# A change to a kernel

A Trainium2 kernel in Tile. Each change is traced through the code before it is run; then its result is given, and at the end why.

## The inputs

From the reference program:

~~~python
D_MODEL = 1024
BATCH = 1
SEQ = 512
DEPTH = 1
DEC_BATCH = 1
DEC_SEQ = 256
PAST_LEN = 128
DA_HEADS = 4
DA_HEAD_DIM = 64
DA_V_DIM = 2 * DA_HEAD_DIM
DA_WIDTH = DA_HEADS * DA_V_DIM
Q_BLOCK = 128
T5_BUCKETS = 32
T5_MAX_DIST = 128
GRID_W = 64
NA_HEADS = 8
NA_HEAD_DIM = 64
NA_WIDTH = NA_HEADS * NA_HEAD_DIM
NA_ROWS_MAX = 8
NA_COLS = 16
SPLIT_SIZES = (
    DA_HEADS * 2 * DA_HEAD_DIM,
    DA_HEADS * 2 * DA_HEAD_DIM,
    DA_WIDTH,
    DA_WIDTH,
    NA_WIDTH,
    NA_WIDTH,
    NA_WIDTH,
    NA_WIDTH,
    2 * D_MODEL,
)
IN_WIDTH = 4 * DA_WIDTH + 4 * NA_WIDTH + 2 * D_MODEL
NORM_EPS = 1e-6
SUBLN_EPS = 1e-5
kernel_name = "gated_diffattn_natten_encoder"
_drawn_inputs = setup_inputs
def setup_inputs(seed: int = 0) -> dict:
    key = jax.random.key(seed)
    ks = jax.random.split(key, 15)
    def nrm(k, shape, scale):
        return jax.random.normal(k, shape, jnp.float32) * scale
    return {
        "x_prompt": nrm(ks[0], (BATCH, SEQ, D_MODEL), 1.0),
        "x_sample": nrm(ks[1], (DEC_BATCH, DEC_SEQ, D_MODEL), 1.0),
        "t5_rel_bias": nrm(ks[2], (T5_BUCKETS, DA_HEADS), 0.5),
        "pre_norm_w": 1.0 + nrm(ks[3], (DEPTH, D_MODEL), 0.05),
        "post_norm_w": 1.0 + nrm(ks[4], (DEPTH, D_MODEL), 0.05),
        "w_in": nrm(ks[5], (DEPTH, D_MODEL, IN_WIDTH), D_MODEL ** -0.5),
        "lambda_q1": nrm(ks[6], (DEPTH, DA_HEAD_DIM), 0.1),
        "lambda_k1": nrm(ks[7], (DEPTH, DA_HEAD_DIM), 0.1),
        "lambda_q2": nrm(ks[8], (DEPTH, DA_HEAD_DIM), 0.1),
        "lambda_k2": nrm(ks[9], (DEPTH, DA_HEAD_DIM), 0.1),
        "subln_w": 1.0 + nrm(ks[10], (DEPTH, DA_V_DIM), 0.05),
        "na_rpb": nrm(ks[11], (DEPTH, NA_HEADS, 2 * NA_ROWS_MAX - 1, 2 * NA_COLS - 1), 0.5),
        "w_o_diff": nrm(ks[12], (DEPTH, DA_WIDTH, D_MODEL), DA_WIDTH ** -0.5),
        "w_o_na": nrm(ks[13], (DEPTH, NA_WIDTH, D_MODEL), NA_WIDTH ** -0.5),
        "w_out": nrm(ks[14], (DEPTH, D_MODEL, D_MODEL), D_MODEL ** -0.5),
    }
def setup_inputs(seed=0):
    import zlib
    import numpy as np
    out = dict(_drawn_inputs(seed))
    spreads = {}
    factors = {'lambda_q1': 3.009, 'lambda_k2': 8.0}
    for name, (base, spread) in spreads.items():
        noise = np.random.default_rng([zlib.crc32(name.encode()), seed]).standard_normal(out[name].shape)
        drawn = base * np.exp(spread * noise) if base else spread * noise
        out[name] = jnp.asarray(drawn.astype(out[name].dtype))
    for name, factor in factors.items():
        out[name] = (out[name] * factor).astype(out[name].dtype)
    return out
~~~

## The kernel

This version passes the check below.

~~~python
from contextlib import ExitStack
import numpy as np
import concourse.bass as bass
import concourse.tile as tile
from concourse import mybir
from concourse.bass_utils import run_bass_kernel_spmd
from concourse.masks import make_identity
F32 = mybir.dt.float32
F32R = mybir.dt.float32r
BF16 = mybir.dt.bfloat16
AF = mybir.ActivationFunctionType
ALU = mybir.AluOpType
P = 128
D = 1024
KT = 8
NP, NS = 512, 256
NT = NP + NS
TT = NT // P
HN = NT // 2
MASKED = -1.0e30
WARM = 9
LAT = dict(st=6.5, tv=2.0, vo=7.0, ss=2.0, s2=4.0, ks=9.0)
def _bucket(rel):
    n = abs(rel)
    b = n if n < 8 else 8 + sum(n >= s for s in (12, 16, 23, 32, 46, 64, 91))
    return b + (16 if rel > 0 else 0)
def _bias_tables(t5, rpb):
    def grid(shape):
        return [a.reshape(-1) for a in np.indices(shape)]
    a = []
    for rows, far in ((8, 48), (4, 32)):
        cq, rq = (x[:, None] for x in grid((P // rows, rows)))
        j, rk = grid((64 + far, rows))
        rel = (rk - rq) * 64 + j - far - cq
        a.append(np.moveaxis(t5[np.vectorize(_bucket)(rel)], -1, 0))
    b = np.full((8, P, 4, 256), MASKED, np.float32)
    def put(kind, own, dr, dc):
        for h in range(8):
            b[h, :, kind][own] = rpb[h][dr[own] + 7, dc[own] + 15]
    def wide(q, k):
        return np.broadcast_arrays(*[x[:, None] for x in q], *[x[None, :] for x in k])
    ci, rq, cj, rk = wide(grid((16, 8)), grid((32, 8)))
    put(0, (cj >= ci) & (cj < ci + 16), rk - rq, cj - ci - 8)
    e, ci, rq, f, cj, rk = wide(grid((2, 8, 8)), grid((2, 16, 8)))
    put(1, e == f, rk - rq, cj + 48 * f - ci - 56 * e)
    for t in range(2):
        ci, rq, cj, rk = wide(grid((32, 4)), grid((64, 4)))
        ci = ci + 32 * t
        start = np.clip(ci - 8, 0, 48)
        put(2 + t, (cj >= start) & (cj < start + 16), rk - rq, cj - ci)
    b = b.reshape(4, 2, P, 4, 256).transpose(0, 2, 3, 1, 4)
    return np.concatenate(a, axis=2), b.reshape(4, P, 2048)
def _ap(t, off, dims):
    return bass.AP(tensor=t.tensor, offset=t.offset + off, ap=[t.ap[0]] + dims)
def encoder(ctx, tc, xT, x_p, x_s, wv, wt, wo, wout, pre_w, post_w, subln, biasA, biasB,
            lams, y_p, y_s):
    nc = tc.nc
    strict = [False]
    class Engine:
        def __init__(self, e):
            self.e = e
        def __getattr__(self, name):
            def call(*a, **k):
                x = getattr(self.e, name)(*a, **k)
                return tc.keep_in_program_order(x) if strict[0] else x
            return call
    vec, act, pol = Engine(nc.vector), Engine(nc.scalar), Engine(nc.gpsimd)
    def mm(*a, **k):
        return tc.keep_in_program_order(nc.tensor.matmul(*a, **k))
    def transpose(*a):
        return tc.keep_in_program_order(nc.tensor.transpose(*a))
    def pool(name, stack=ctx, side="left", **kw):
        return stack.enter_context(tc.tile_pool(name=name, side=side, **kw))
    const = pool("const", bufs=1)
    wpool = pool("wpool", bufs=3)
    hT_ctx = ctx.enter_context(ExitStack())
    hpool = pool("hpool", hT_ctx, bufs=1)
    vB_ctx = ctx.enter_context(ExitStack())
    vBpool = pool("vBpool", vB_ctx, bufs=1)
    vA_ctx = ctx.enter_context(ExitStack())
    vApool = pool("vApool", vA_ctx, bufs=1)
    dps = pool("dps", bufs=4, space=bass.MemoryType.PSUM)
    sps = pool("sps", bufs=2, space=bass.MemoryType.PSUM)
    tps = pool("tps", bufs=2, space=bass.MemoryType.PSUM)
    dpool = pool("dram", bufs=1, space=bass.MemoryType.DRAM)
    def dense_tile(nm):
        return dps.tile([P, 512], F32, tag="d", name=nm)
    def sc_tile(nm):
        return sps.tile([P, 512], F32, tag="s", name=nm)
    def tp_tile(nm):
        return tps.tile([P, 512], F32, tag="t", name=nm)
    prew = const.tile([P, KT], F32, name="prew")
    nc.sync.dma_start(prew, pre_w)
    st = ctx.enter_context(ExitStack())
    spool = pool("start", st, side="right", bufs=1)
    warm = spool.tile([P, 512], BF16, name="warm")
    vec.memset(warm, 0.0)
    warm_ps = tp_tile("warm_ps")
    for _ in range(WARM):
        mm(warm_ps, warm[:, 0:P], warm, start=True, stop=True)
    warm_s = const.tile([P, 1], F32, name="warm_s")
    act.copy(warm_s, warm[:, 0:1])
    ident = const.tile([P, P], F32, name="ident")
    make_identity(nc, ident)
    mhalf = const.tile([P, TT], F32, name="mhalf")
    vec.memset(mhalf, -0.5)
    def load_raw(src, nm):
        raw = wpool.tile([P, 512], F32, tag="raw", bufs=6, name=nm)
        nc.sync.dma_start(raw, src)
        return raw
    def split(raw, nm, dst=None, bufs=3):
        hi = (dst or wpool).tile([P, 512], F32R, tag="hi", bufs=bufs, name=nm + "h")
        lo = (dst or wpool).tile([P, 512], F32R, tag="lo", bufs=bufs, name=nm + "l")
        split_to(hi, lo, raw)
        return hi, lo
    def load_w(src, nm, dst=None, bufs=3):
        return split(load_raw(src, nm), nm, dst, bufs)
    def split_to(hi, lo, src):
        act.copy(hi, src)
        vec.tensor_tensor(lo, src, hi.bitcast(F32), ALU.subtract)
    def tok_rows(xp, xs, j):
        if j < 4:
            return bass.AP(tensor=xp.tensor, offset=xp.offset + 16 * j * D,
                           ap=[[D, 16], [64 * D, 8], [1, D]])
        return bass.AP(tensor=xs.tensor, offset=xs.offset + 32 * (j - 4) * D,
                       ap=[[D, 32], [64 * D, 4], [1, D]])
    xk = [spool.tile([P, NT], F32, name=f"x{k}") for k in range(KT)]
    def sp_dma(*a):
        tc.keep_in_program_order(nc.sync.dma_start(*a))
    def start_loads(k):
        first = slice(0, NT if k else NT // 2)
        sp_dma(xk[k][:, first], xT[:, k, first])
        raws[k] = wpool.tile([P, 512], F32, tag="raw", bufs=6, name=f"wv{k}")
        sp_dma(raws[k], wv[k])
        if k == 0:
            sp_dma(xk[k][:, NT // 2:], xT[:, k, NT // 2:])
    raws = {}
    for k in range(4):
        start_loads(k)
    vA = [vApool.tile([P, 512], F32, name=f"vA{j}") for j in range(TT)]
    vB = [vBpool.tile([P, 512], F32, name=f"vB{j}") for j in range(TT)]
    acc = spool.tile([P, NT], F32, name="acc")
    ones = const.tile([P, P], F32, name="ones")
    vec.memset(ones, 1.0)
    rstd = const.tile([P, TT], F32, name="rstd")
    xp_hl = []
    def h_pair(tag, nm, n=NT):
        return (hpool.tile([P, n], F32R, tag="h" + tag, name="h" + nm),
                hpool.tile([P, n], F32R, tag="l" + tag, name="l" + nm))
    def xprep(k):
        hi, lo = h_pair(f"{k}", f"p{k}")
        xp_hl.append((hi, lo))
        n = NT if k else NT // 2
        for f in [slice(a, a + n) for a in range(0, NT, n)]:
            act.activation(hi[:, f], xk[k][:, f], AF.Copy, scale=prew[:, k:k + 1])
            vec.scalar_tensor_tensor(lo[:, f], xk[k][:, f], prew[:, k:k + 1],
                                           hi[:, f].bitcast(F32), ALU.mult, ALU.subtract)
    def v_psum(nm):
        return [dense_tile(f"{nm}d{i}") for i in range(4)] + [sc_tile(f"{nm}s{i}") for i in range(2)]
    def n_mms(out, xh, xl, whi, wlo, first, last, by_part=False):
        terms = ((xh, whi, first, False), (xh, wlo, False, False), (xl, whi, False, last))
        todo = [(j, o, t) for j, o in out for t in range(3)]
        for j, o, t in sorted(todo, key=lambda x: x[2]) if by_part else todo:
            x, w, a, z = terms[t]
            mm(o, x[:, j * P:(j + 1) * P], w, start=a, stop=z)
    def squares(k):
        o = acc if k == 0 else spool.tile([P, NT], F32, tag="sq", bufs=2, name=f"sq{k}")
        act.activation(o, xk[k], AF.Square)
        if k:
            vec.tensor_tensor(acc, acc, o, ALU.add)
    def rstd_rows():
        rp = [tp_tile("rp0"), tp_tile("rp1")]
        for j in range(TT):
            mm(rp[1][:, NS + j:NS + j + 1], acc[:, j * P:(j + 1) * P], ones[:, 0:1],
               start=True, stop=True)
        ms = spool.tile([P, TT], F32, name="ms")
        vec.tensor_scalar(ms, rp[1][:, NS:NS + TT], 1.0 / D, 1e-6, ALU.mult, ALU.add)
        pol.tensor_tensor(rstd, ms, mhalf, ALU.pow)
        diag = spool.tile([P, TT, P], F32, tag="ty", bufs=4, name="diag")
        vec.tensor_tensor(
            diag, _ap(ident, 0, [[0, TT], [1, P]]), _ap(rstd, 0, [[1, TT], [0, P]]), ALU.mult)
        for j in range(TT):
            mm(rp[j // 4][:, (j % 4) * P:(j % 4 + 1) * P], ones, diag[:, j],
               start=True, stop=True)
        vec.tensor_copy(rb[:, 0:NP], rp[0])
        vec.tensor_copy(rb[:, NP:NT], rp[1][:, 0:NS])
    va_ps = v_psum("va")
    rb = spool.tile([P, NT], F32, name="rb")
    xprep(0)
    for k in range(KT):
        w = split(raws[k], f"wv{k}")
        if k + 4 < KT:
            start_loads(k + 4)
        if k == 0:
            squares(0)
        for q in (1, 2) if k == 0 else (k + 2,):
            if q < KT:
                xprep(q)
                squares(q)
        if k == 4:
            sub8 = const.tile([P, 1], F32, name="sub8")
            nc.sync.dma_start(sub8, subln)
            lv = spool.tile([P, 4, 64], F32, name="lv")
            nc.sync.dma_start(lv, bass.AP(tensor=lams.tensor, offset=lams.offset,
                                          ap=[[0, P], [64, 4], [1, 64]]))
        n_mms(list(enumerate(va_ps)), *xp_hl[k], *w, k == 0, k == KT - 1, k < 2)
        if k == 5:
            rstd_rows()
    def v_out(dst, ps):
        for j in range(TT):
            if j % 2:
                vec.tensor_scalar(dst[j], ps[j], rstd[:, j:j + 1], None, ALU.mult)
            else:
                act.activation(dst[j], ps[j], AF.Copy, scale=rstd[:, j:j + 1])
    w = load_w(wv[KT], "wv8")
    v_out(vA, va_ps)
    X, Y, Z = [None] * KT, [None] * 4, [None] * 4
    N1, N2 = slice(0, HN), slice(HN, NT)
    def sub(eng, o, a, b):
        eng.tensor_tensor(o, a, b, ALU.subtract)
    tys = [None] * 4
    def new_split(d, i, nm, src):
        d[i] = h_pair(f"{nm}{i}", f"{nm}{i}_", src.shape[1])
        split_to(*d[i], src)
    def h_diffs(k):
        ha, hb = xk[k], xk[k + 4]
        ty = tys[k] = spool.tile([P, NT], F32, tag="ty", bufs=4, name=f"ty{k}")
        vec.scalar_tensor_tensor(ha, ha, prew[:, k:k + 1], rb, ALU.mult, ALU.mult)
        sub(vec, ty[:, N1], ha[:, N2], ha[:, N1])
        vec.scalar_tensor_tensor(hb, hb, prew[:, k + 4:k + 5], rb, ALU.mult, ALU.mult)
        sub(vec, ty[:, N2], hb[:, N2], ty[:, N1])
        new_split(Y, k, "y", ty)
    def h_first(k):
        X[k] = h_pair(f"{k}", f"{k}_")
        split_to(*[t[:, N1] for t in X[k]], xk[k][:, N1])
    def h_lower(k):
        new_split(X, k + 4, "", xk[k + 4])
    def h_across(k):
        tz = spool.tile([P, HN], F32, tag="tz", bufs=2, name=f"tz{k}")
        sub(vec, tz, xk[k + 4][:, N2], xk[k][:, N2])
        new_split(Z, k, "z", tz)
    def h_last(k):
        t4 = xk[k][:, N2]
        sub(vec, t4, xk[k + 4][:, N1], tys[k][:, N2])
        split_to(*[t[:, N2] for t in X[k]], t4)
    vec.tensor_scalar(sub8, sub8, 0.8, None, ALU.mult)
    vb_ps = [dense_tile("vbd0"), dense_tile("vbd1"), sc_tile("vbs0"), sc_tile("vbs1"),
             tp_tile("vbt0"), tp_tile("vbt1")]
    ks = (0, 4, 1, 5, 2, 6, 3, 7)
    for n, k in enumerate(ks):
        n_mms(list(enumerate(vb_ps)), *xp_hl[k], *w, n == 0, n == KT - 1)
        if n + 1 < KT:
            w = load_w(wv[KT + ks[n + 1]], f"wv{KT + ks[n + 1]}")
        if k < 4:
            h_diffs(k)
        else:
            h_first(k - 4)
    v_out(vB, vb_ps)
    def blocks(X, Y, Z):
        return {
            "B11": lambda k: [t[:, N1] for t in X[k]], "T4": lambda k: [t[:, N2] for t in X[k]],
            "B21": lambda k: [t[:, N1] for t in X[k + 4]],
            "B22": lambda k: [t[:, N2] for t in X[k + 4]],
            "T1": lambda k: [t[:, N1] for t in Y[k]], "T2": lambda k: [t[:, N2] for t in Y[k]],
            "T3": lambda k: Z[k],
        }
    hblk = blocks(X, Y, Z)
    lsum = const.tile([P, 2], F32, name="lsum")
    for i in range(2):
        vec.tensor_tensor(lv[:, 2 * i], lv[:, 2 * i], lv[:, 2 * i + 1], ALU.mult)
        vec.tensor_reduce(lsum[:, i:i + 1], lv[:, 2 * i], mybir.AxisListType.X, ALU.add)
    act.activation(lsum, lsum, AF.Exp)
    nlam = const.tile([P, 1], F32, name="nlam")
    vec.tensor_tensor(nlam, lsum[:, 1:2], lsum[:, 0:1], ALU.subtract)
    vec.tensor_scalar(nlam, nlam, 0.2, None, ALU.subtract)
    zd = [dpool.tile([P, NT], F32, name=f"zd{k}") for k in range(KT)]
    od = [dpool.tile([P, NT], F32, name=f"od{k}") for k in range(KT)]
    gd = [dpool.tile([P, NT], F32, name=f"gd{k}") for k in range(2 * KT)]
    rows_of = (slice(0, 64), slice(64, P))
    def stack_tiles(nm):
        return tuple(stk.tile([P, NT], F32R, tag="stk", name=nm + a) for a in "hl")
    def make_q(ts, src, n):
        hi, lo = ts[0][:, n], ts[1][:, n]
        act.activation(hi, src, AF.Copy, scale=0.125)
        vec.scalar_tensor_tensor(lo, src, 0.125, hi.bitcast(F32), ALU.mult, ALU.subtract)
    def make_k(ts, src, n):
        split_to(ts[0][:, n], ts[1][:, n], src)
    def score_mms(outs, q, k, qsl, ksl):
        for a, b, first, last in ((0, 0, True, False), (0, 1, False, False), (1, 0, False, True)):
            for m, o in enumerate(outs):
                mm(o, qsl(q[a][rows_of[m]]), ksl(k[b][rows_of[m]]), start=first, stop=last)
    def w_blocks(ia, ib, nm):
        a1, a2, b1, b2 = [load_raw(wt[n, :, s * 512:(s + 1) * 512], f"{nm}{n}{s}")
                          for n in (ia, ib) for s in range(2)]
        s1, s2, s4 = [wpool.tile([P, 512], F32, tag="sum", name=f"{nm}s{i}") for i in (1, 2, 4)]
        vec.tensor_tensor(s1, b1, b2, ALU.add)
        vec.tensor_tensor(s2, s1, a1, ALU.subtract)
        vec.tensor_tensor(b1, a1, b1, ALU.subtract)
        vec.tensor_tensor(s4, a2, s2, ALU.subtract)
        return {"A11": a1, "A12": a2, "A22": b2, "S1": s1, "S2": s2, "S3": b1, "S4": s4}
    def product(ps, w, h, first, nm):
        whi, wlo = split(w, nm)
        more = dict(skip_group_check=not first)
        for k in range(4):
            wh, wl = whi[:, k * P:(k + 1) * P], wlo[:, k * P:(k + 1) * P]
            rh, rl = hblk[h](k)
            mm(ps, wh, rh, start=first and k == 0, stop=False, **more)
            mm(ps, wh, rl, start=False, stop=False, **more)
            mm(ps, wl, rh, start=False, stop=k == 3, **more)
            yield 0.49
    held = []
    def pair(ia, ib, nm, use):
        w = w_blocks(ia, ib, nm)
        def bank(i):
            return dense_tile(f"{nm}x{i}")[:, 0:HN]
        def so_far(t, x):
            m = cpool.tile([P, HN], F32, tag=t, name=f"{nm}{t}")
            act.copy(m, x)
            return m
        def add(o, x):
            vec.tensor_tensor(o, o, x, ALU.add)
        x1 = bank(1)
        yield from product(x1, w["A11"], "B11", True, nm + "p1")
        m1 = so_far("m1", x1)
        if held:
            yield from held.pop()()
        x3 = bank(3)
        yield from product(x3, w["S1"], "T1", True, nm + "p5")
        m5 = so_far("m5", x3)
        yield from product(x1, w["S2"], "T2", False, nm + "p6")
        u2 = so_far("u2", x1)
        x2 = bank(2)
        yield from product(x2, w["A12"], "B21", True, nm + "p2")
        add(m1, x2)
        use(0, 0, m1)
        yield from product(x1, w["S3"], "T3", False, nm + "p7")
        add(m5, x1)
        use(1, 1, m5)
        yield from product(x3, w["S4"], "B22", False, nm + "p3")
        add(u2, x3)
        use(0, 1, u2)
        def tail():
            yield from product(x1, w["A22"], "T4", False, nm + "p4")
            yield from use(1, 0, x1) or ()
        held.append(tail)
    halves = (N1, N2)
    def qk_pair(kind, i, ia):
        nm = f"{kind}{i}"
        made = []
        def use(tile_, half, src):
            if not made:
                made.extend(stack_tiles(f"{a}{nm}") for a in "qk")
            qs, ks = made
            (make_k if tile_ else make_q)(ks if tile_ else qs, src, halves[half])
            if (tile_, half) == (1, 0):
                val[kind + "q", i], val[kind + "k", i] = qs, ks
                return [(kind + "k", i)]
        yield from pair(ia, ia + 1, nm, use)
    def spill_pair(ia, ib, da, db, nm):
        gate = nm[0] == "g"
        def use(tile_, half, src):
            t = src
            if (tile_, half) == (1, 0):
                t = cpool.tile([P, HN], F32, tag="c21", bufs=1, name=f"{nm}c21")
            if gate:
                act.activation(t, src, AF.Tanh, scale=0.5)
            elif t is not src:
                act.copy(t, src)
            src = t
            nc.sync.dma_start((db if tile_ else da)[:, halves[half]], src)
        yield from pair(ia, ib, nm, use)
    def bias_table(kind, n):
        src = (biasA if kind == "A" else biasB)[n]
        t = tabpool.tile([P, 2048], F32, tag="tab", name=f"tab{kind}{n}")
        nc.sync.dma_start(t[:, 0:src.shape[1]], src)
        val["tab" + kind, n] = t
    def a_bias(h, gi, i):
        t = val["tabA", h]
        off, rows, far, cols = ((0, 8, 48, 16), (896, 4, 32, 32))[gi]
        a = off + (far - cols * i) * rows
        return t[:, a:a + 64 * rows].rearrange("p (c r) -> p c r", r=rows)
    def a_group(h, t0, nq, rows, gi):
        nk = nq * P
        x = {}
        key = ("A", h, t0)
        def banks(i):
            nm = f"{h}_{t0}_{i}"
            both = [sc_tile(f"sc{nm}{m}") for m in range(2)]
            for n in range(512 // nk):
                f = slice(n * nk, (n + 1) * nk)
                q0 = t0 + (i + n) * P
                x["sc", i + n] = [sc[:, f] for sc in both]
                score_mms(x["sc", i + n], val["Aq", h], val["Ak", h],
                          lambda t: t[:, q0:q0 + P], lambda t: t[:, t0:t0 + nk])
        def scores(i):
            if nk == 512 or i == 0:
                banks(i)
                for n in range(512 // nk):
                    soft(i + n)
                return (512 // nk) * 3.4 * nk / 2400
            return 0.0
        def soft(i):
            nm = f"{h}_{t0}_{i}"
            b = a_bias(h, gi, i)
            if i == 0:
                x["linv"] = small.tile([P, 4, 2], F32, tag="linv", name=f"linv{h}_{t0}")
                x["ss"] = small.tile([P, 4], F32, tag="ss", name=f"ss{h}_{t0}")
            linv = x["linv"]
            pm = []
            st_ = small.tile([P, 4], F32, tag="st", name=f"st{nm}")
            for m, sc in enumerate(x["sc", i]):
                p = ppool.tile([P, 512], F32, tag="p", name=f"p{nm}{m}")
                vec.tensor_tensor_reduce(
                    out=p[:, 0:nk].rearrange("p (c r) -> p c r", r=rows),
                    in0=sc.rearrange("p (c r) -> p c r", r=rows), in1=b, scale=-1.0,
                    scalar=3.0e38, op0=ALU.add, op1=ALU.min, accum_out=st_[:, m:m + 1])
                act.activation(p[:, 0:nk], p[:, 0:nk], AF.Exp, bias=st_[:, m:m + 1],
                                     scale=-1.0, accum_out=st_[:, 2 + m:3 + m])
                pm.append(p)
            vec.reciprocal(linv[:, i], st_[:, 2:4])
            cf = small.tile([P, 1], F32, tag="cf", name=f"cf{nm}")
            vec.tensor_scalar(cf, linv[:, i, 1:2], st_[:, 2:3], nlam, ALU.mult, ALU.mult)
            vec.scalar_tensor_tensor(pm[0][:, 0:nk], pm[1][:, 0:nk], cf, pm[0][:, 0:nk],
                                           ALU.mult, ALU.add)
            x["p", i] = pm[0]
        def turn(i):
            nm = f"{h}_{t0}_{i}"
            pt = tp_tile(f"pt{nm}")
            for k in range(nq):
                transpose(pt[:, k * P:(k + 1) * P], x["p", i][:, k * P:(k + 1) * P], ident)
            pT = ptpool.tile([P, 512], F32, tag="pT", name=f"pT{nm}")
            act.copy(pT[:, 0:nk], pt[:, 0:nk])
            x["t", i] = pT
            return nq * 0.109
        def pv(i):
            nm = f"{h}_{t0}_{i}"
            if i == 0:
                x["o"] = (tp_tile if t0 == 0 else sc_tile)(f"o{h}_{t0}")
            o = x["o"][:, i * P:(i + 1) * P]
            for k in range(nq):
                mm(o, x["t", i][:, k * P:(k + 1) * P], vA[t0 // P + k][:, h * P:(h + 1) * P],
                   start=k == 0, stop=k == nq - 1)
            jk = ppool.tile([P, P], F32, tag="jk", bufs=3, name=f"jk{nm}")
            act.activation(jk, o, AF.Square, scale=x["linv"][:, i, 0:1],
                                 accum_out=x["ss"][:, i:i + 1])
            if i == nq - 1:
                norm()
            return nq * 0.218
        def norm():
            nm = f"{h}_{t0}"
            fr = small.tile([P, 4], F32, tag="fr", name=f"fr{nm}")
            vec.tensor_scalar(fr[:, 0:nq], x["ss"][:, 0:nq], 1.0 / 128.0, 1e-5,
                                    ALU.mult, ALU.add)
            pol.tensor_tensor(fr[:, 0:nq], fr[:, 0:nq], mhalf[:, 0:nq], ALU.pow)
            vec.tensor_tensor(fr[:, 0:nq], fr[:, 0:nq], x["linv"][:, 0:nq, 0], ALU.mult)
            on = ppool.tile([P, 512], F32, tag="p", name=f"on{nm}")
            for i in range(nq):
                act.activation(on[:, i * P:(i + 1) * P], x["o"][:, i * P:(i + 1) * P],
                                     AF.Copy, scale=fr[:, i:i + 1])
            x["on"] = on
        def out():
            nm = f"{h}_{t0}"
            ot = tp_tile(f"ot{nm}")
            for i in range(nq):
                transpose(ot[:, i * P:(i + 1) * P], x["on"][:, i * P:(i + 1) * P], ident)
            uf = ppool.tile([P, 512], F32, tag="p", name=f"uf{nm}")
            act.activation(uf[:, 0:nk], ot[:, 0:nk], AF.Copy, scale=sub8)
            nc.sync.dma_start(od[h][:, t0:t0 + nk], uf[:, 0:nk])
            return nq * 0.109
        s = {}
        for i in range(nq):
            deps = [(("Ak", h), LAT["ks"])] + ([(key + ("s", i - 1), LAT["ss"])] if i else [])
            s["s", i] = (key + ("s", i), deps, lambda i=i: scores(i))
            s["t", i] = (key + ("t", i), [(key + ("s", i), LAT["st"])], lambda i=i: turn(i))
            s["v", i] = (key + ("v", i), [(key + ("t", i), LAT["tv"])], lambda i=i: pv(i))
        s["o"] = (key + ("o",), [(key + ("v", nq - 1), LAT["vo"])], out)
        return s
    def a_head(h):
        p, q = a_group(h, 0, 4, 8, 0), a_group(h, NP, 2, 4, 1)
        q["s", 0][1].append((p["s", 3][0], 3.0))
        order = [p["s", 0], p["s", 1], p["s", 2], p["t", 0], p["s", 3], p["v", 0], p["t", 1],
                 q["s", 0], p["v", 1], p["t", 2], q["s", 1], p["v", 2], p["t", 3], p["v", 3],
                 q["t", 0], q["v", 0], q["t", 1], q["v", 1]]
        return order, [p["o"], q["o"]]
    def b_pair(pr):
        x = {}
        key = ("B", pr)
        def shape(i):
            if i < 3:
                return (lambda t: t[:, 64 + i * P:64 + (i + 1) * P],
                        lambda t: t[:, i * P:(i + 2) * P],
                        lambda t: t[:, 64 + i * P:64 + (i + 1) * P], (i, i + 1), 0)
            if i == 3:
                return (lambda t: t, lambda t: _ap(t, 0, [[384, 2], [1, 128]]),
                        lambda t: _ap(t, 0, [[448, 2], [1, 64]]), (0, 3), 1)
            return (lambda t: t[:, NP + (i - 4) * P:NP + (i - 3) * P],
                    lambda t: t[:, NP:NT],
                    lambda t: t[:, (i - 4) * P:(i - 3) * P], (4, 5), i - 2)
        def scores(i):
            both = [sc_tile(f"bs{pr}_{i}{hh}") for hh in range(2)]
            for n in range(2):
                f = slice(n * 256, (n + 1) * 256)
                qs, ks = val["Bq", pr], val["Bk", pr]
                qsl, ksl, _, _, _ = shape(i + n)
                if i + n == 3:
                    qe = []
                    for a in range(2):
                        e = stk.tile([P, P], F32R, tag="qe", bufs=2, name=f"qe{pr}_{a}")
                        vec.tensor_copy(e.rearrange("p (a c) -> p a c", a=2),
                                              _ap(qs[a].bitcast(F32), 0, [[448, 2], [1, 64]]))
                        qe.append(e)
                    qs = qe
                score_mms([sc[:, f] for sc in both], qs, ks, qsl, ksl)
            for n in range(2):
                soft(i + n, [sc[:, n * 256:(n + 1) * 256] for sc in both])
            return 0.82
        def soft(i, sc):
            nm = f"{pr}_{i}"
            bt = shape(i)[4]
            p = ppool.tile([P, 512], F32, tag="p", name=f"bp{nm}")
            st_ = small.tile([P, 4], F32, tag="st", name=f"bst{nm}")
            for hh in range(2):
                f = slice(hh * 256, (hh + 1) * 256)
                vec.tensor_tensor_reduce(
                    out=p[:, f], in0=sc[hh], in1=val["tabB", pr][:, bt * 512 + hh * 256:bt * 512 + (hh + 1) * 256], scale=-1.0, scalar=3.0e38,
                    op0=ALU.add, op1=ALU.min, accum_out=st_[:, hh:hh + 1])
                act.activation(p[:, f], p[:, f], AF.Exp, bias=st_[:, hh:hh + 1], scale=-1.0,
                                     accum_out=st_[:, 2 + hh:3 + hh])
            li = small.tile([P, 2], F32, tag="li", name=f"bli{nm}")
            vec.reciprocal(li, st_[:, 2:4])
            for hh in range(2):
                f = slice(hh * 256, (hh + 1) * 256)
                vec.tensor_scalar(p[:, f], p[:, f], li[:, hh:hh + 1], None, ALU.mult)
            x["p", i] = p
        def turn(i):
            nm = f"{pr}_{i}"
            pt = tp_tile(f"bpt{nm}")
            for k in range(4):
                transpose(pt[:, k * P:(k + 1) * P], x["p", i][:, k * P:(k + 1) * P], ident)
            pT = ptpool.tile([P, 512], F32, tag="pT", name=f"bpT{nm}")
            act.copy(pT, pt)
            x["t", i] = pT
            return 0.44
        def pv(i):
            nm = f"{pr}_{i}"
            _, _, osl, vts, _ = shape(i)
            if i in (0, 4):
                x["o"] = tp_tile(f"ob{nm}")
            o_p, pT = x["o"], x["t", i]
            for hh in range(2):
                h = 2 * pr + hh
                for k in range(2):
                    mm(osl(o_p[hh * 64:(hh + 1) * 64]), vB[vts[k]][:, h * 64:(h + 1) * 64],
                       pT[:, (2 * hh + k) * P:(2 * hh + k + 1) * P], start=k == 0, stop=k == 1)
            if i in (3, 5):
                t0, n = (0, NP) if i == 3 else (NP, NS)
                uf = ppool.tile([P, 512], F32, tag="p", name=f"buf{nm}")
                act.copy(uf[:, 0:n], o_p[:, 0:n])
                nc.sync.dma_start(od[4 + pr][:, t0:t0 + n], uf[:, 0:n])
            return 0.88
        s = {}
        first = 0.0 if pr else 2.0
        for i in range(6):
            if i % 2 == 0:
                deps = [(("Bk", pr), LAT["ks"])] + ([(key + ("s", i - 2), LAT["s2"])] if i else [])
                s["s", i] = (key + ("s", i), deps, lambda i=i: scores(i))
            more = [(key + ("t", 2), 2.2)] if i == 3 else []
            s["t", i] = (key + ("t", i),
                         [(key + ("s", i & 6), LAT["st"] + (1.5 if i & 1 else first))] + more,
                         lambda i=i: turn(i))
            s["v", i] = (key + ("v", i), [(key + ("t", i | 1), LAT["tv"])], lambda i=i: pv(i))
        s["s", 4][1].append((key + ("t", 1), LAT["tv"]))
        return [s[a, i] for a, i in (("s", 0), ("s", 2), ("t", 0), ("t", 1), ("s", 4), ("v", 0),
                                     ("v", 1), ("t", 2), ("t", 3), ("v", 2), ("v", 3), ("t", 4),
                                     ("t", 5), ("v", 4), ("v", 5))]
    val, ended = {}, {}
    def weave(dense, steps):
        now, dense_left = 0.0, True
        steps = list(steps)
        while steps or dense_left:
            if steps:
                name, deps, emit = steps[0]
                known = all(d in ended for d, _ in deps)
                ready = max([ended[d] + lat for d, lat in deps], default=0.0) if known else None
                if known and (ready <= now or not dense_left):
                    now = max(now, ready) + emit()
                    ended[name] = now
                    steps.pop(0)
                    continue
            try:
                got = next(dense)
                if isinstance(got, tuple):
                    ended[got] = now
                else:
                    now += got
            except StopIteration:
                dense_left = False
    def dense_work():
        fill = [(2 + 6 * i, 5 + 6 * i, zd[2 * i], zd[2 * i + 1], f"z{i}") for i in range(4)]
        gate = [(24 + 2 * c, 25 + 2 * c, gd[2 * c], gd[2 * c + 1], f"g{c}") for c in range(KT)]
        fill = [fill[0], gate[0], fill[1], gate[1], fill[2], gate[2], fill[3]] + gate[3:]
        per = (2, 1, 1, 1, 1, 1, 1, 1)
        for n in range(8):
            yield from qk_pair("AB"[n // 4], n % 4, 3 * n)
            for _ in range(per[n]):
                yield from spill_pair(*fill.pop(0))
        for f in fill:
            yield from spill_pair(*f)
        yield from held.pop()()
    def bias_step(kind, n):
        def emit():
            bias_table(kind, n)
            return 0.0
        return ((kind, "bias", n), [], emit)
    steps = [bias_step("A", 0)]
    late = []
    for h in range(4):
        ah, outs_ = a_head(h)
        ah.insert(1, bias_step("A", h + 1) if h < 3 else bias_step("B", 0))
        ah[1:1] = late
        late = outs_
        steps += ah
    for pr in range(4):
        bp = b_pair(pr)
        if pr < 3:
            bp.insert(2, bias_step("B", pr + 1))
        bp[2:2] = late
        late = []
        steps += bp
    dense = dense_work()
    for _ in range(4):
        next(dense)
    for rest in (h_lower, h_across, h_last):
        for k in range(4):
            rest(k)
    st.close()
    com = ctx.enter_context(ExitStack())
    cpool = pool("cpool", com, side="right", bufs=2)
    stk = pool("stk", com, side="right", bufs=8)
    ppool = pool("ppool", com, side="right", bufs=5)
    ptpool = pool("ptpool", com, side="right", bufs=2)
    small = pool("small", com, side="right", bufs=4)
    tabpool = pool("tabpool", com, side="right", bufs=2)
    weave(dense, steps)
    vA_ctx.close()
    vB_ctx.close()
    com.close()
    p4 = ctx.enter_context(ExitStack())
    u = []
    for k in reversed(range(KT)):
        up = pool(f"u{k}", p4, side="right", bufs=1)
        u.insert(0, tuple(up.tile([P, NT], F32R, name=f"u{a}{k}") for a in "hl"))
        if k == 6:
            tzpool = pool("tzpool", p4, side="right", bufs=1)
    gpool = pool("gpool", p4, side="right", bufs=5)
    zpool = pool("zpool", p4, side="right", bufs=2)
    more = ExitStack()
    ztmp = pool("ztmp", more, side="right", bufs=2)
    gates = {}
    def load_gate(c, s):
        g = gates[c, s] = gpool.tile([P, NT], F32, tag="g", name=f"gt{c}{s}")
        nc.sync.dma_start(g, gd[2 * c + s])
    cs = (0, 4, 1, 5, 2, 6, 3, 7)
    order = [(c, s) for s in range(2) for c in cs[:3]] + [(c, s) for c in cs[3:] for s in range(2)]
    raw_o, split_o, y_ps = {}, {}, {}
    def o_raw(n):
        if n < len(order):
            c, s = order[n]
            raw_o[n] = load_raw(wo[c, :, s * 512:(s + 1) * 512], f"wo{c}{s}")
    def o_split(n):
        split_o[n] = split(raw_o.pop(n), "wo%d%d" % order[n])
    for n in range(3):
        o_raw(n)
    o_split(0)
    def u_prep(k):
        zp = zpool if k % 2 or k > 3 else ztmp
        zt = zp.tile([P, NT], F32, tag="zt", name=f"zt{k}")
        ot = zp.tile([P, NT], F32, tag="ot", name=f"ot{k}")
        nc.sync.dma_start(zt, zd[k])
        nc.sync.dma_start(ot, od[k])
        act.activation(zt, zt, AF.Silu)
        vec.tensor_tensor(zt, zt, ot, ALU.mult)
        act.activation(u[k][0], zt, AF.Copy, scale=0.5)
        vec.scalar_tensor_tensor(u[k][1], zt, 0.5, u[k][0].bitcast(F32), ALU.mult, ALU.subtract)
    for k in range(4):
        u_prep(k)
    for n in range(5):
        load_gate(*order[n])
    more.close()
    hT_ctx.close()
    mpool = pool("mpool", bufs=1)
    xpool = pool("xpool", bufs=1)
    MX, MY, MZ = [None] * KT, [None] * 4, [None] * 4
    part = {}
    def m_pair(nm, n=NT):
        return (mpool.tile([P, n], F32R, name="mh" + nm), mpool.tile([P, n], F32R, name="ml" + nm))
    def m_split(pr, f, src):
        split_to(pr[0][:, f], pr[1][:, f], src)
    def merge_first(c, m):
        k = c % 4
        if c < 4:
            MX[k], MY[k] = m_pair(f"x{k}"), m_pair(f"y{k}")
            ty = zpool.tile([P, NT], F32, tag="ot", name=f"mty{k}")
            m_split(MX[k], N1, m[:, N1])
            sub(vec, ty[:, N1], m[:, N2], m[:, N1])
            m_split(MY[k], N1, ty[:, N1])
            part[k] = m, ty
            return
        ha, ty = part[k]
        MX[c], MZ[k] = m_pair(f"x{c}"), m_pair(f"z{k}", HN)
        sub(vec, ty[:, N2], m[:, N2], ty[:, N1])
        tz = tzpool.tile([P, HN], F32, tag="tz", bufs=1, name=f"mtz{k}")
        if k < 3:
            merge_diffs(pol, ha, ty, tz, m)
        m_split(MY[k], N2, ty[:, N2])
        part[k] = ha, ty, tz, m
    def merge_diffs(eng, ha, ty, tz, m):
        sub(eng, tz, m[:, N2], ha[:, N2])
        sub(eng, ha[:, N2], m[:, N1], ty[:, N2])
    def merge_x(k):
        m_split(MX[k + 4], slice(0, NT), part[k][3])
    def merge_last(k):
        ha, ty, tz, m = part[k]
        if k == 3:
            merge_diffs(vec, ha, ty, tz, m)
        m_split(MZ[k], slice(0, HN), tz)
        m_split(MX[k], N2, ha[:, N2])
    def rb_tile(src, nm, where):
        t = where.tile([P, 512], F32, tag="rb", bufs=4, name=nm)
        nc.sync.dma_start(t, src)
        return t
    def x_right(k, where):
        return [rb_tile(wout[q + k, 1], f"wx{k}{q}", where) for q in (0, 4)]
    def x_sum(k):
        S.append(xpool.tile([P, 512], F32, tag="sum", bufs=4, name=f"xs{k}"))
        pol.tensor_tensor(S[k], *x_right(k, xpool), ALU.add)
    A11, A12, A21, A22, S = [], [], [], [], []
    def gate_mults(n):
        c, s = order[n]
        g = gates[c, s]
        for i, y in enumerate(y_ps.pop(n)):
            vec.scalar_tensor_tensor(g[:, halves[i]], g[:, halves[i]], 1.0, y, ALU.add, ALU.mult)
        if s:
            mf = zpool.tile([P, NT], F32, tag="zt", name=f"mf{c}")
            vec.tensor_tensor(mf, gates[c, 0], gates[c, 1], ALU.add)
            return c, mf
    ws = {}
    def x_split(prod, k, src, *where):
        nm = f"x{prod}{k}"
        if where:
            t = ws[prod, k] = [w[0].tile([P, 512], F32R, tag=w[1], bufs=w[2], name=nm + a)
                               for w, a in zip(where, "hl")]
            split_to(*t, src)
        else:
            ws[prod, k] = split(src, nm)
    pending = None
    gates_at = {4: (5,), 5: (6, 7), 6: (8, 9)}
    gates_at.update({n: (n + 2, n + 3) for n in range(8, 13, 2)})
    for n, (c, s) in enumerate(order):
        if n == 12:
            strict[0] = True
        bank = (dense_tile, sc_tile, dense_tile)[n % 3]
        ps = y_ps[n] = [bank(f"y{c}{s}{i}")[:, 0:HN] for i in range(2)]
        whi, wlo = split_o.pop(n)
        for k in range(4):
            wh, wl = whi[:, k * P:(k + 1) * P], wlo[:, k * P:(k + 1) * P]
            uh, ul = u[4 * s + k]
            for w_, r_, a, z in ((wh, uh, k == 0, False), (wh, ul, False, False),
                                 (wl, uh, False, k == 3)):
                for i in range(2):
                    mm(ps[i], w_, r_[:, halves[i]], start=a, stop=z)
        o_raw(n + 3)
        if n + 1 < len(order):
            o_split(n + 1)
        if n < 2:
            for k in (4 + 2 * n, 5 + 2 * n):
                u_prep(k)
        merged = gate_mults(n - 1) if n else None
        for i in gates_at.get(n, ()):
            load_gate(*order[i])
        if pending is not None:
            merge_last(pending)
            pending = None
        if merged:
            merge_first(*merged)
            if merged[0] >= 4:
                pending = merged[0] - 4
                merge_x(pending)
        if 6 <= n < 10:
            x_sum(n - 6)
        if n in (11, 12):
            for t, a in zip(x_right(n - 11, xpool), (A21, A22)):
                a.append(t)
        if n == 13:
            A11 += [load_raw(wout[k, 0], f"wx{k}a") for k in range(4)]
        if n == 14:
            x_split(1, 0, A11[0])
            x_split(1, 1, A11[1], (wpool, "sum", 3), (wpool, "sum", 3))
        if n == 15:
            x_split(1, 2, A11[2])
    mblk = blocks(MX, MY, MZ)
    def x_mms(x, prod, blk, k, i, first=False, f=slice(0, 512)):
        sh, sl = [a[:, i * P:(i + 1) * P] for a in mblk[blk](k)]
        w = ws[prod, k]
        more = dict(skip_group_check=not first)
        mm(x[:, f], sh, w[0][:, f], start=first and k == 0, stop=False, **more)
        mm(x[:, f], sh, w[1][:, f], start=False, stop=False, **more)
        mm(x[:, f], sl, w[0][:, f], start=False, stop=k == 3, **more)
    def x_product(xs, prod, blk, first=False, steps=None):
        for k, i in steps or [(k, i) for k in range(4) for i in range(3)]:
            x_mms(xs[i], prod, blk, k, i, first)
    x1 = [tp_tile("o1t0"), tp_tile("o1t1"), sc_tile("o1s")]
    x3 = [sc_tile("o3s"), dense_tile("o3d0"), dense_tile("o3d1")]
    c, mf = gate_mults(15)
    x_split(1, 3, A11[3])
    x_product(x1, 1, "B11", True)
    x_split(5, 0, S[0])
    merge_first(c, mf)
    x_split(5, 1, S[1])
    merge_x(3)
    merge_last(3)
    p4.close()
    fpool = pool("fpool", side="right", bufs=1)
    kpool = pool("kpool", side="right", bufs=1)
    xrpool = pool("xrpool", side="right", bufs=1)
    for k in (2, 3):
        for t, a in zip(x_right(k, fpool), (A21, A22)):
            a.append(t)
    A12 += [load_raw(wout[4 + k, 0], f"wx{k}c") for k in range(4)]
    postb = kpool.tile([P, D], F32, name="postb")
    nc.sync.dma_start(postb, bass.AP(tensor=post_w.tensor, offset=post_w.offset,
                                     ap=[[0, P], [1, D]]))
    sq = kpool.tile([P, TT, 3], F32, name="sq")
    vec.memset(sq, 1e-6)
    rs = kpool.tile([P, TT], F32, name="rs")
    m1, m5, u2, y4 = [[kpool.tile([P, 512], F32, name=f"{nm}_{i}") for i in range(3)]
                      for nm in ("m1", "m5", "u2", "y4")]
    yt = [(m1[j], y4[j]) if j < 3 else (u2[j - 3], m5[j - 3]) for j in range(TT)]
    def so_far(m, xs):
        for i in range(3):
            act.copy(m[i], xs[i])
    def add(o, x):
        vec.tensor_tensor(o, o, x, ALU.add)
    def use(b, t, src, last=False, tiles=range(3)):
        for i in tiles:
            j = i + 3 * t
            jk = fpool.tile([P, 512], F32, tag="jk", bufs=2, name=f"jk{b}{j}")
            act.activation(jk, src[i], AF.Square, scale=1.0 / 32.0, accum_out=sq[:, j, b:b + 1])
        for i in tiles:
            j = i + 3 * t
            if last:
                root(j)
            vec.tensor_tensor(yt[j][b], src[i], postb[:, b * 512:(b + 1) * 512], ALU.mult)
    def root(j):
        r = rs[:, j:j + 1]
        vec.tensor_reduce(r, sq[:, j], mybir.AxisListType.X, ALU.add)
        pol.tensor_tensor(r, r, mhalf[:, 0:1], ALU.pow)
    def finish(j):
        rows = tok_rows(y_p, y_s, j)
        for s, y in enumerate(yt[j]):
            vec.scalar_tensor_tensor(y, y, rs[:, j:j + 1], xr[j][:, s * 512:s * 512 + 512],
                                     ALU.mult, ALU.add)
            (act if s and j == 2 else nc.sync).dma_start(
                bass.AP(tensor=rows.tensor, offset=rows.offset + s * 512,
                        ap=list(rows.ap[:2]) + [[1, 512]]), y)
    def s2(k):
        pol.tensor_tensor(S[k], S[k], A11[k], ALU.subtract)
    def s4(k):
        pol.tensor_tensor(S[k], A12[k], S[k], ALU.subtract)
    s2(0)
    s2(1)
    x_split(5, 2, S[2])
    s2(2)
    so_far(m1, x1)
    x_split(5, 3, S[3])
    s2(3)
    x_product(x3, 5, "T1", True)
    for k in range(4):
        pol.tensor_tensor(A21[k], A11[k], A21[k], ALU.subtract)
    for k in range(4):
        x_split(6, k, S[k])
        s4(k)
        if k == 1:
            so_far(m5, x3)
    x_product(x1, 6, "T2")
    for k in range(4):
        x_split(3, k, S[k])
        if k == 1:
            so_far(u2, x1)
    x_product(x3, 3, "B22")
    for k in range(4):
        x_split(4, k, A22[k], (kpool, "x4h", 4), (xpool, "sum", 4))
        x_split(7, k, A21[k])
        if k == 1:
            for i in range(3):
                add(u2[i], x3[i])
    x_product(x1, 7, "T3")
    xr = [None] * TT
    for j in (3, 4, 5, 0, 1, 2):
        xr[j] = xrpool.tile([P, D], F32, tag="xr", bufs=6, name=f"xr{j}")
        nc.sync.dma_start(xr[j], tok_rows(x_p, x_s, j))
    use(0, 1, u2)
    for k in range(4):
        x_split(2, k, A12[k])
        if k == 1:
            for i in range(3):
                add(m5[i], x1[i])
    x2 = [dense_tile(f"o2d{i}") for i in range(3)]
    x_product(x2, 2, "B21", True)
    use(1, 1, m5, True)
    for j in range(3, TT):
        finish(j)
    for i in range(3):
        for k in range(4):
            x_mms(x1[i], 4, "T4", k, i)
    for i in range(3):
        add(m1[i], x2[i])
    use(0, 0, m1)
    for i in range(3):
        use(1, 0, x1, True, (i,))
        finish(i)
def _layout(i):
    x_p = np.ascontiguousarray(i["x_prompt"][0])
    x_s = np.ascontiguousarray(i["x_sample"][0])
    xp = x_p.reshape(8, 64, D).transpose(1, 0, 2).reshape(NP, D)
    xs = x_s.reshape(4, 64, D).transpose(1, 0, 2).reshape(NS, D)
    xT = np.concatenate([xp, xs]).T.reshape(KT, P, NT).transpose(1, 0, 2)
    w = i["w_in"][0]
    def cols(a, n):
        return w[:, a:a + n].reshape(KT, P, n).transpose(1, 0, 2)
    def rows(m):
        return m.reshape(KT, P, 512)
    order = []
    for h in range(4):
        order += [h * P, 512 + h * P, 1536 + h * P]
    for h in range(4):
        order += [2048 + h * P, 2560 + h * P, 3584 + h * P]
    for c in range(8):
        order += [4096 + c * P, 5120 + c * P]
    wt = np.stack([cols(a, P).reshape(P, 1024) for a in order])
    wv = np.concatenate([rows(w[:, a:a + 512]) for a in (1024, 3072)])
    wo = np.concatenate([i["w_o_diff"][0], i["w_o_na"][0]])
    wo = wo.reshape(KT, P, KT, P).transpose(2, 1, 0, 3).reshape(KT, P, 1024)
    wx = i["w_out"][0]
    wout = wx.reshape(KT, P, 2, 512).transpose(0, 2, 1, 3)
    bias_a, bias_b = _bias_tables(i["t5_rel_bias"], i["na_rpb"][0])
    lams = np.stack([i[n][0] for n in ("lambda_q1", "lambda_k1", "lambda_q2", "lambda_k2")])
    return {
        "xT": xT, "x_p": x_p, "x_s": x_s, "wv": wv, "wt": wt, "wo": wo, "wout": wout,
        "pre_w": i["pre_norm_w"][0].reshape(KT, P).T, "post_w": i["post_norm_w"][0],
        "subln": i["subln_w"][0].reshape(P, 1), "biasA": bias_a, "biasB": bias_b, "lams": lams,
    }
def kernel(**inputs):
    import concourse.bacc as bacc
    arrays = {k: np.ascontiguousarray(v) for k, v in
              _layout({k: np.asarray(v) for k, v in inputs.items()}).items()}
    nc = bacc.Bacc("TRN2", target_bir_lowering=False, num_devices=1)
    args = [nc.dram_tensor(n, a.shape, mybir.dt.from_np(a.dtype), kind="ExternalInput").ap()
            for n, a in arrays.items()]
    outs = [nc.dram_tensor(n, s, F32, kind="ExternalOutput").ap()
            for n, s in (("y_p", (NP, D)), ("y_s", (NS, D)))]
    with tile.TileContext(nc) as tc, ExitStack() as ctx:
        encoder(ctx, tc, *args, *outs)
    r = run_bass_kernel_spmd(nc, [arrays], core_ids=[0])
    res = r.results[0]
    return res["y_p"].reshape(1, NP, D), res["y_s"].reshape(1, NS, D)
~~~

## The check

Each version is built for the chip and then run in the instruction-level simulator with its race detector on. The run must end, and the outputs must be finite and agree with the reference within bounds. A version can fail by a data race, a semaphore race, a deadlock, NaN or inf, wrong values, a read of memory that it has not written, or a refusal by the build. The simulator fills memory that was never written with NaN and refuses most reads of bytes that still belong to an earlier tile. Tile gives a tile its slot at its first write; tiles of one tag take their slots in the order in which the code first writes them, while other ready work may be reordered; a deadlock over slots is found when the kernel is built.

## Change 1, to the kernel above

~~~diff
--- before.py
+++ after.py
@@ -158,9 +158,10 @@
     def v_psum(nm):
         return [dense_tile(f"{nm}d{i}") for i in range(4)] + [sc_tile(f"{nm}s{i}") for i in range(2)]
     def n_mms(out, xh, xl, whi, wlo, first, last, by_part=False):
-        terms = ((xh, whi, first, False), (xh, wlo, False, False), (xl, whi, False, last))
+        terms = ((xh, whi, first, False), (xh, wlo, False, last and by_part),
+                 (xl, whi, False, last and not by_part))
         todo = [(j, o, t) for j, o in out for t in range(3)]
-        for j, o, t in sorted(todo, key=lambda x: x[2]) if by_part else todo:
+        for j, o, t in sorted(todo, key=lambda x: -x[2] % 3) if by_part else todo:
             x, w, a, z = terms[t]
             mm(o, x[:, j * P:(j + 1) * P], w, start=a, stop=z)
     def squares(k):
@@ -168,22 +169,24 @@
         act.activation(o, xk[k], AF.Square)
         if k:
             vec.tensor_tensor(acc, acc, o, ALU.add)
-    def rstd_rows():
-        rp = [tp_tile("rp0"), tp_tile("rp1")]
+    rp = []
+    def mean_squares():
+        rp.extend([tp_tile("rp0"), tp_tile("rp1")])
         for j in range(TT):
             mm(rp[1][:, NS + j:NS + j + 1], acc[:, j * P:(j + 1) * P], ones[:, 0:1],
                start=True, stop=True)
         ms = spool.tile([P, TT], F32, name="ms")
         vec.tensor_scalar(ms, rp[1][:, NS:NS + TT], 1.0 / D, 1e-6, ALU.mult, ALU.add)
         pol.tensor_tensor(rstd, ms, mhalf, ALU.pow)
-        diag = spool.tile([P, TT, P], F32, tag="ty", bufs=4, name="diag")
         vec.tensor_tensor(
             diag, _ap(ident, 0, [[0, TT], [1, P]]), _ap(rstd, 0, [[1, TT], [0, P]]), ALU.mult)
+    def rstd_rows():
         for j in range(TT):
             mm(rp[j // 4][:, (j % 4) * P:(j % 4 + 1) * P], ones, diag[:, j],
                start=True, stop=True)
         vec.tensor_copy(rb[:, 0:NP], rp[0])
         vec.tensor_copy(rb[:, NP:NT], rp[1][:, 0:NS])
+    diag = spool.tile([P, TT, P], F32, tag="ty", bufs=4, name="diag")
     va_ps = v_psum("va")
     rb = spool.tile([P, NT], F32, name="rb")
     xprep(0)
@@ -203,8 +206,12 @@
             lv = spool.tile([P, 4, 64], F32, name="lv")
             nc.sync.dma_start(lv, bass.AP(tensor=lams.tensor, offset=lams.offset,
                                           ap=[[0, P], [64, 4], [1, 64]]))
-        n_mms(list(enumerate(va_ps)), *xp_hl[k], *w, k == 0, k == KT - 1, k < 2)
-        if k == 5:
+        outs = list(enumerate(va_ps))
+        for o in (outs[:3], outs[3:]) if k == 0 else (outs,):
+            n_mms(o, *xp_hl[k], *w, k == 0, k == KT - 1, k < 2)
+        if k == 4:
+            mean_squares()
+        if k == 6:
             rstd_rows()
     def v_out(dst, ps):
         for j in range(TT):
@@ -864,9 +871,11 @@
                 bass.AP(tensor=rows.tensor, offset=rows.offset + s * 512,
                         ap=list(rows.ap[:2]) + [[1, 512]]), y)
     def s2(k):
-        pol.tensor_tensor(S[k], S[k], A11[k], ALU.subtract)
+        vec.tensor_tensor(S[k], S[k], A11[k], ALU.subtract)
     def s4(k):
-        pol.tensor_tensor(S[k], A12[k], S[k], ALU.subtract)
+        vec.tensor_tensor(S[k], A12[k], S[k], ALU.subtract)
+    def s3(k):
+        vec.tensor_tensor(A21[k], A11[k], A21[k], ALU.subtract)
     s2(0)
     s2(1)
     x_split(5, 2, S[2])
@@ -876,8 +885,6 @@
     s2(3)
     x_product(x3, 5, "T1", True)
     for k in range(4):
-        pol.tensor_tensor(A21[k], A11[k], A21[k], ALU.subtract)
-    for k in range(4):
         x_split(6, k, S[k])
         s4(k)
         if k == 1:
@@ -885,6 +892,7 @@
     x_product(x1, 6, "T2")
     for k in range(4):
         x_split(3, k, S[k])
+        s3(k)
         if k == 1:
             so_far(u2, x1)
     x_product(x3, 3, "B22")
~~~

### Trace

1. The diff, hunk by hunk.
   - `n_mms`: the `by_part` order becomes `-x[2] % 3`, and the stop flags move. It touches the `va_ps` banks.
   - `rstd_rows` is cut into `mean_squares` (rp tiles of tag "t", `ms`, `rstd`, `diag`) and `rstd_rows` (rp, `rb`). `diag` (tag "ty", 4 slots) is named earlier.
   - k loop: at k == 0 the six banks are done as three and three. `mean_squares` is called at k == 4 and `rstd_rows` at k == 6 (before, both parts ran at k == 5).
   - `s2` and `s4` move from `pol` to `vec`, and a new `s3` runs on `vec`. They touch S, A11, A12 and A21.
   - The loop that computed A21 before the `x_split(6, ...)` loop goes; `s3(k)` runs inside the `x_split(3, ...)` loop.

2. Does `n_mms` still start and stop each bank once? `-x[2] % 3` is `(-t) % 3`: t = 0, 1, 2 give 0, 2, 1, so the order is t0, t2, t1. t0 carries `first`, so each bank's first matmul has start. With `by_part`, t1 comes last and carries `last and by_part`. `by_part` is k < 2 and `last` is k == 7, so only the other branch ever sets stop, on t2, which is last there. The calls for `vb_ps` leave `by_part` False and keep the old flags. Closed by `k == 0, k == KT - 1, k < 2`.

3. Is the three-and-three split sound? `outs[:3]` reads columns 0 to 383 of hi and lo, and xprep(0) writes halves of 384. Each bank is touched by one call only, and each gets its own start on its own bank. Closed.

4. Does the split of the norm keep its tiles? `warm_ps`, then rp1, then rp0 are the first writes of tag "t", the same sequence as before. `rp[1][:, NS:NS + TT]` is read by `ms` before `rstd_rows` writes columns 0 to 255 of rp1, and the start flags there clear bits, not data, as the Trainium skill says on its PSUM page. `diag` is first written before ty0, so the fifth "ty" tile waits for it, and its last reader at k == 6 comes before `h_diffs(3)`. No cycle there.

5. Is `acc` complete at k == 4? Squares are issued by `squares(0)` at k == 0 and by `for q in (1, 2) if k == 0 else (k + 2,)`: at k = 0 squares 0, 1, 2; k = 1: 3; k = 2: 4; k = 3: 5; k = 4: 6; k = 5: 7. `mean_squares` at the end of k == 4 reads `acc` in the code before `squares(7)` adds to it. Tile keeps that read before the later write, so there is no race, but 128 of the 1024 channels are missing. The sum is about 7/8 of its value, still divided by D, and `rstd` is about sqrt(8/7) = 1.069 times too large. Scores scale by about 1.14. This is a finite, wrong normalisation, if the kernel ever runs.

6. Are the new operands of `s2`, `s3`, `s4` legal? All are F32 SBUF tiles [128, 512], two inputs starting at partition 0, so they start in one quadrant. VectorE takes them. `x_split(7, k, A21[k])` comes after `s3(k)` in the code, and `x_split(4, ...)` reads A22 only. Values close.

7. Moving `s3` lengthens the life of A11. Who waits for A11's slots? `load_raw` uses `tag="raw", bufs=6`. A11 is `[load_raw(wout[k, 0], ...) for k in range(4)]` at n == 13. A12 is `[load_raw(wout[4 + k, 0], ...) for k in range(4)]` after the loop. The earlier wo tiles are consumed by `o_split`, the last (15) at n == 14. So A11[0..3] and A12[0], A12[1] fill six slots, and A12[2] and A12[3] must each wait for a release.

8. Which of the six can be released first? A11[k] is read by `x_split(1, k, ...)`, by `s2(k)` and last by `s3(k)`. A12[0] and A12[1] are read by `s4` and last by `x_split(2, k, A12[k])`, far later. So the DMA into A12[2] needs some `s3(k)` finished; the earliest is `s3(0)`.

9. Can `s3(0)` run before A12[2] is needed? `s4(2)` is `vec.tensor_tensor(S[k], A12[k], S[k], ALU.subtract)` and reads A12[2]. The code on `vec` runs: x_split(6, 0), s4(0), x_split(6, 1), s4(1), x_split(6, 2), s4(2), x_split(6, 3), s4(3), then x_split(3, 0), s3(0). `s3(0)` comes after all four `s4`.

10. Might the scheduler lift `s3(0)` over `s4(2)`? Its own inputs, A11[0] and A21[0], would be ready. But `strict[0] = True` is set at n == 12, and every `vec` call after that returns `tc.keep_in_program_order(x)`. `vec` is the wrapped `Engine(nc.vector)`. So `s3(0)` stays behind `s4(2)`.

11. The cycle: s4(2) waits for the load of A12[2]; the load waits for the slot of A11[0] (or of another A11); that release waits for `s3(0)`; `s3(0)` waits on the vector queue behind `s4(2)`. Before the change the three-operand chain on `pol` ran the A21 subtractions for all k before any `s4`, so A11 was released before `s4(2)`. Nothing in the changed code replaces that order.

12. Does any other choice of slots avoid it? The demand is eight tiles live over six slots, and every A11 tile still has an `s3` reader ahead, all behind `s4(2)`. S, A21 and A22 lie under other tags, "sum" and "rb", and give nothing to "raw". The cycle holds on every schedule.

13. Weighing. Two faults: the incomplete `acc` of step 5 would give wrong values, and the slot cycle of steps 7 to 12 stops the build while it places the tiles, before any value is computed. The cycle is certain and met first. The forecast is a deadlock over the "raw" slots; if program order on `vec` did not bind, wrong values would follow.

Verdict before the run: it deadlocks (chance of passing: 2 in 100).

### Result

The version deadlocked.

~~~text
DeadlockException: Deadlock detected!
Tile wx2c_6341 (needed by I-6342, InstDMACopy from kernel.py::109) is waiting for a slot of tag 'raw' of pool 'wpool' (bufs=6); all of that tag's slots are held by wx0a_6143, wx0c_6337, wx1a_6145, wx1c_6339, wx2a_6147, wx3a_6149.
If the tiles on a line above must be live at the same time, raise bufs= for their tag or give some of them another tag.
  line 970, in kernel: with tile.TileContext(nc) as tc, ExitStack() as ctx:
~~~

## Trying a fix

Steps 7 to 12 found the deadlock: `wx2c` is A12[2], and the six "raw" holders are A11[0..3] (`wx0a` to `wx3a`) and A12[0..1] (`wx0c`, `wx1c`). A repair must put `s3(0)` and `s3(1)` ahead of `s4(2)` and `s4(3)`. Step 5's incomplete `acc` is mended too.

~~~diff
--- before.py
+++ after.py
@@ -210,5 +210,5 @@
         for o in (outs[:3], outs[3:]) if k == 0 else (outs,):
             n_mms(o, *xp_hl[k], *w, k == 0, k == KT - 1, k < 2)
-        if k == 4:
+        if k == 5:
             mean_squares()
         if k == 6:
@@ -887,4 +887,5 @@
     for k in range(4):
         x_split(6, k, S[k])
+        s3(k)
         s4(k)
         if k == 1:
@@ -893,5 +894,4 @@
     for k in range(4):
         x_split(3, k, S[k])
-        s3(k)
         if k == 1:
             so_far(u2, x1)
~~~

`s3(0)` and `s3(1)` now finish with A11[0] and A11[1] before `s4(2)` and `s4(3)` need A12[2] and A12[3], so six "raw" slots suffice. `s3` reads only A11 and A21, whose "rb" slots are already theirs. At k == 5 `acc` holds all eight squares, and `rstd_rows` still follows at k == 6. The risk left is another wait on the ordered vector queue, now that `s2`, `s3` and `s4` share it with the splits; the traced "hi" and "lo" releases show none. Chance of passing: 91 in 100.

The patched version passed the check.

The run confirms that the build gets past the "raw" slots and that the values hold; the patched version was not run on a chip. The patch cures the cycle. "A repair must put `s3(0)` and `s3(1)` ahead of `s4(2)` and `s4(3)`" is too strong: `s3(1)` need only precede `s4(3)`, and the message names more slots or another tag as other repairs. The try's "the traced "hi" and "lo" releases show none" has no support in the trace, which follows no release of those tags; that the build was not stopped there is known from the run alone. Of the two tiles that `s3` reads, only A21 lies under "rb"; A11 lies under "raw". It gives up `s3` beside `x_split(3, ...)` and the mean squares at k == 4; no run tested that move alone.

## Why change 1 failed

A load into a full tag waits for the last reader of some tile that holds a slot. Where that reader and an instruction that needs the load stand on one engine kept in program order, the reader has to come first. The rule comes from `bufs=6` and `tc.keep_in_program_order`. In the first kernel the `pol` loop over A21 stood before every `s4`, which kept it.

On a chip. The build stops while the instructions are being ordered, so no program exists and nothing reaches a chip.

The trace in hindsight. Steps 7 to 11 decided the case and hold; the message bears them out.

Step 12 holds for the order of the failing version: every `s3` comes after `s4(3)`, so eight tiles would have to be live over six slots. The patched version changes that order.

Step 5 holds by the printed code: `squares(7)` is issued at k == 5, after the early read. No run showed its wrong values, since the build stopped first and the patched version mends both faults at once. Step 10 leaned on `keep_in_program_order` by its name, and the deadlock agrees with it.

To carry over. When the last reader of a tile from a full tag is moved later on an engine kept in program order, check that no instruction now before it on that engine needs, directly or through another engine's work, a tile that can get a slot only after that reader.
